# Hybrid attention and gated-MLP block with merge gates and final normalisation

A Trainium2 kernel in Tile, and a series of changes to it. Each change is traced through the code, then its result is given.

The kernel runs one block on a 1024 by 1024 input. It projects q, k and v, builds a spatially mixed MLP branch in `vm`, and computes softmax attention, with operands split into a high part and a residual. The middle part makes 64 `scores` calls in the order of `hs`, five ahead of `mix`. Each call subtracts the row maximum, applies `Exp`, splits the result into fp16 halves and transposes them by DMA into `T16[j, qt]` on two `ptr` slots; `mix` multiplies these by `vS` into `og[j]`, and the `fill_a`, `fill_b` and `fill_u` steps of `plan` run between. Afterwards the gates, projections, output matmuls and the final RMS normalisation follow, ordered by tracked tile dependencies and by the slots of each tag.

## The inputs

The reference program's inputs, by name, type and shape:

~~~text
x: float32 [1, 1024, 1024]
norm_gain: float32 [1, 1024]
w_in: float32 [1, 1024, 4864]
q_gain: float32 [1, 64]
k_gain: float32 [1, 64]
w_proj_attn: float32 [1, 512, 1024]
ln_v_gain: float32 [1, 512]
ln_v_bias: float32 [1, 512]
w_spatial: float32 [1, 8, 128, 128]
b_spatial: float32 [1, 8, 128]
w_proj_gmlp: float32 [1, 512, 1024]
b_merge: float32 [1, 2, 1024]
w_out: float32 [1, 1024, 1024]
final_gain: float32 [1024]
~~~

## The kernel

This version passes the check below.

~~~python
import math
from contextlib import ExitStack
import concourse.bass as bass
import concourse.tile as tile
from concourse import mybir
from concourse.masks import make_identity
from concourse._compat import with_exitstack
F32 = mybir.dt.float32
F32R = mybir.dt.float32r
F16 = mybir.dt.float16
AF = mybir.ActivationFunctionType
ALU = mybir.AluOpType
AX = mybir.AxisListType
P = 128
NT = 8
D = 1024
EPS = 1e-6
PSCALE = 32768.0
VSCALE = 16384.0
QKMAX = 32768.0
GELU_C = math.sqrt(2.0 / math.pi)
W_VIN, W_Q, W_KV, W_TR, W_PROJ, W_OUT = 0, 4, 8, 10, 38, 46
C_GAIN, C_BM, C_LNG, C_LNB, C_BSP, C_QG, C_QGS, C_KG, C_KGS, C_COS, C_SIN, C_END = (
    0, 8, 24, 28, 32, 544, 608, 672, 736, 800, 1312, 1824)
@with_exitstack
def hybrid_block_kernel(
    ctx: ExitStack,
    tc: tile.TileContext,
    x: bass.AP,
    xT: bass.AP,
    wall: bass.AP,
    cst: bass.AP,
    fgr: bass.AP,
    wsp: bass.AP,
    out: bass.AP,
):
    nc = tc.nc
    act, dve, pool, pe = nc.scalar, nc.vector, nc.gpsimd, nc.tensor
    sb = ctx.enter_context(tc.tile_pool(name="sb", bufs=1))
    ps = ctx.enter_context(tc.tile_pool(name="ps", bufs=1, space=bass.MemoryType.PSUM))
    NWARM = 10
    NWE = (act, act)
    NWL = (dve, dve)
    BUFS = {"xh": 8, "xl": 8, "T16": 4, "vS": 1, "P": 2, "p16": 2, "og": 2, "rB": 1, "gg": 6}
    def t4(tag, name, dt=F32, shape=(P, 1024)):
        return sb.tile(list(shape), dt, tag=tag, bufs=BUFS[tag], name=name)
    def t2(name, dt=F32):
        return sb.tile([P, 512], dt, tag="t2", bufs=4, name=name)
    def t8(tag, bufs, name, dt=F32R):
        return sb.tile([P, 2, 1024], dt, tag=tag, bufs=bufs, name=name)
    def junk(name):
        return ps_o(name)
    def small(name, n=1):
        return sb.tile([P, n], F32, tag=f"sm{n}", bufs=8 if n == 1 else 3, name=name)
    def const(shape, name, dt=F32):
        return sb.tile(shape, dt, tag=name, bufs=1, name=name)
    def ps_s(name):
        return ps.tile([P, 1024], F32, tag="S", bufs=3, name=name)
    def ps_o(name):
        return ps.tile([P, 512], F32, tag="o", bufs=1, name=name)
    def ps_z(name):
        return ps.tile([P, 512], F32, tag="z", bufs=1, name=name)
    def ps_oz(i, name):
        return (ps_z if i % 2 else ps_o)(name)
    def H(h):
        return slice(512 * h, 512 * h + 512)
    def C(c):
        return slice(128 * c, 128 * c + 128)
    def heads(ap):
        return ap.rearrange("p (h d) -> p h d", d=64)
    mhalf = const([P, 16], "mhalf")
    dve.memset(mhalf, -0.5)
    mscale = const([P, 1], "mscale")
    dve.memset(mscale, 2.0 ** -28)
    warm = const([P, 1], "warm")
    act.activation(warm, mhalf[:, 0:1], AF.Exp)
    cs = const([P, C_BSP], "cs")
    gain = cs[:, C_GAIN:C_GAIN + 8]
    ident = t2("ident")[:, 0:P]
    make_identity(nc, ident)
    identr = const([P, P], "identr", F32R)
    dve.tensor_copy(identr, ident)
    kT8 = sb.tile([P, 8, 1024], F16, tag="kT", bufs=1, name="kT8")
    kT, identh = kT8[:, 0:4, :], kT8[:, 4, 0:P]
    dve.tensor_copy(identh, ident)
    ones = t2("ones")[:, 0:P]
    dve.memset(ones, 1.0)
    def hi_part(eng, hi, raw):
        if eng is pool:
            pool.tensor_scalar(out=hi, in0=raw, scalar1=1.0, scalar2=1.0, op0=ALU.mult, op1=ALU.mult)
        elif eng is act:
            act.copy(hi, raw)
        else:
            dve.tensor_copy(hi, raw)
    def split(hi, lo, raw, eng, eng_lo=dve):
        hi_part(eng, hi, raw)
        eng_lo.tensor_tensor(out=lo, in0=raw, in1=hi if hi.dtype == F16 else hi.bitcast(F32), op=ALU.subtract)
    def load_w(i, half, tag="wraw", bufs=4):
        raw = sb.tile([P, 512], F32, tag=tag, bufs=bufs, name=f"wraw{i}{half}")
        nc.sync.dma_start(out=raw, in_=wall[i, :, H(half)])
        return raw
    def stream_w(i, half, eng=pool, eng_lo=dve):
        raw = load_w(i, half)
        hi = sb.tile([P, 512], F32R, tag="wh", bufs=3, name=f"wh{i}{half}")
        lo = sb.tile([P, 512], F32R, tag="wl", bufs=3, name=f"wl{i}{half}")
        split(hi, lo, raw, eng, eng_lo)
        return hi, lo
    def power_rstd(dst, ssq, n, inv):
        dve.tensor_scalar(out=dst, in0=ssq, scalar1=inv, scalar2=EPS, op0=ALU.mult, op1=ALU.add)
        pool.tensor_tensor(out=dst, in0=dst, in1=mhalf[:, 0:n], op=ALU.pow)
    warmp = ps_z("warmp")
    for i in range(NWARM):
        pe.matmul(warmp[:, 0:P], ones, ones, start=True, stop=True)
    xh, xl = [], []
    def first_w(j):
        nc.sync.dma_start(out=wr[:, 256 * j:256 * j + 256], in_=wall[W_KV, :, 256 * j:256 * j + 256])
    def load_x(dt):
        raw = t4("T16", f"xraw{dt}")
        hi = t4("xh", f"xh{dt}", F32R)
        lo = t4("xl", f"xl{dt}", F32R)
        cuts = [slice(0, 256), slice(256, 512), H(1)] if dt == 0 else [H(0), H(1)] if dt < 3 else [slice(0, 1024)]
        for i, r in enumerate(cuts):
            nc.sync.dma_start(out=raw[:, r], in_=xT[C(dt), r])
            if dt == 0 and i == 0:
                nc.scalar.dma_start(out=cs, in_=cst[:, 0:C_BSP])
            if dt == 0 and i != 1:
                first_w(i // 2)
        for r in cuts:
            act.activation(hi[:, r], raw[:, r], AF.Copy, scale=gain[:, dt:dt + 1])
            dve.scalar_tensor_tensor(out=lo[:, r], in0=raw[:, r], scalar=gain[:, dt:dt + 1], in1=hi[:, r].bitcast(F32),
                                     op0=ALU.mult, op1=ALU.subtract)
        xh.append(hi)
        xl.append(lo)
        return raw
    ssx = const([P, NT], "ssx")
    def add_square(tt):
        xn = t4("og", f"xn{tt}")
        nc.sync.dma_start(out=xn, in_=x[C(tt), :])
        act.activation(xn, xn, AF.Square, accum_out=ssx[:, tt:tt + 1])
    def mm3(o, ah, al, bh, bl, start, stop):
        pe.matmul(o, ah, bh, start=start, stop=False)
        pe.matmul(o, ah, bl, start=False, stop=False)
        pe.matmul(o, al, bh, start=False, stop=stop)
    kvs = [ps_s(f"kv{b}") for b in range(2)]
    kvb = [s[:, H(h)] for s in kvs for h in range(2)]
    for i in range(4):
        for j in range(2):
            dt = 2 * i + j
            if dt == 0:
                wh = sb.tile([P, 512], F32R, tag="wh", bufs=3, name="whk0")
                wl = sb.tile([P, 512], F32R, tag="wl", bufs=3, name="wlk0")
                wr = sb.tile([P, 512], F32, tag="wraw", bufs=4, name="wrawk0")
            raw = load_x(dt)
            if i == 0:
                r = slice(256 * j, 256 * j + 256)
                split(wh[:, r], wl[:, r], wr[:, r], act)
            elif j == 0:
                wh, wl = stream_w(W_KV + i // 2, i % 2, act)
            r = slice(256 * j, 256 * j + 256)
            for tt in range(NT):
                o = kvb[tt // 2][:, 256 * (tt % 2):256 * (tt % 2) + 256]
                mm3(o, xh[dt][:, C(tt)], xl[dt][:, C(tt)], wh[:, r], wl[:, r],
                    dt == 0 and tt % 2 == 0, dt == 7 and tt % 2 == 1)
    kn = t4("T16", "kn")
    vn = t4("T16", "vn")
    for b in range(4):
        src = kvb[b].rearrange("p (t e) -> p t e", e=256)
        r = slice(256 * b, 256 * b + 256)
        act.copy(kn[:, r].rearrange("p (t e) -> p t e", e=128), src[:, :, 0:128])
        dve.tensor_copy(vn[:, r].rearrange("p (t e) -> p t e", e=128), src[:, :, 128:256])
    def nat_weights(first, dts, between=None):
        ws = []
        for dt in dts:
            raw = load_w(first + dt // 2, dt % 2)
            if dt % 2 == 0:
                hi = t4("P" if dt < 4 else "p16", f"nh{first}{dt}", F32R)
            if dt % 4 == 0:
                lo = t8("ptr", 2, f"nl{first}{dt}")
            l = lo[:, dt % 4 // 2, H(dt % 2)]
            split(hi[:, H(dt % 2)], l, raw, NWE[dt % 2], NWL[dt % 2])
            ws.append((hi[:, H(dt % 2)], l))
            if between is not None:
                between(dt)
        return ws
    def nat_group(name, g, ws):
        sp = ps_s(f"{name}{g}")
        for dt in range(8):
            for k in range(2):
                c = C(2 * g + k)
                mm3(sp[:, H(k)], xh[dt][:, c], xl[dt][:, c], ws[dt][0], ws[dt][1], dt == 0, dt == 7)
        return sp
    wv = nat_weights(W_VIN, range(8), add_square)
    ssp = ps_z("ssx")
    gsq = small("gsq")
    gs = const([P, NT], "gs")
    act.activation(gs, gain, AF.Square, accum_out=gsq)
    pe.matmul(ssp[:, 16:17], ones, gsq, start=True, stop=True)
    gsc = const([P, 6], "gsc")
    dve.tensor_scalar(out=gsc[:, 0:1], in0=ssp[:, 16:17], scalar1=2.0 ** -16, scalar2=1e-30, op0=ALU.mult, op1=ALU.add)
    pool.tensor_tensor(out=gsc[:, 0:1], in0=gsc[:, 0:1], in1=mhalf[:, 0:1], op=ALU.pow)
    dve.reciprocal(gsc[:, 1:2], gsc[:, 0:1])
    dve.tensor_scalar(out=gs, in0=gain, scalar1=gsc[:, 0:1], scalar2=None, op0=ALU.mult)
    rstd = const([P, NT], "rstd")
    power_rstd(rstd, ssx, NT, 1.0 / D)
    bmh = const([P, 16], "bmh")
    dve.tensor_scalar(out=bmh, in0=cs[:, C_BM:C_BM + 16], scalar1=0.5, scalar2=None, op0=ALU.mult)
    rstdh = const([P, NT], "rstdh")
    dve.tensor_scalar(out=rstdh, in0=rstd, scalar1=0.5, scalar2=None, op0=ALU.mult)
    rsq = const([P, NT], "rsq")
    dve.tensor_tensor(out=rsq, in0=rstd, in1=rstd, op=ALU.mult)
    wsh = t4("og", "wsh", F32R)
    wsl = t4("og", "wsl", F32R)
    wsr = []
    for h in range(2):
        raw = sb.tile([P, 512], F32, tag="wraw", bufs=4, name=f"wspr{h}")
        wsr.append(raw)
        nc.sync.dma_start(out=raw, in_=wsp[:, H(h)])
        split(wsh[:, H(h)], wsl[:, H(h)], raw, act)
    bsp = t2("bsp")
    nc.sync.dma_start(out=bsp, in_=cst[:, C_BSP:C_BSP + 512])
    bterm = sb.tile([P, 4, 128], F32, tag="wraw", bufs=4, name="bterm")
    for h in range(2):
        pt = ps_o(f"wsum{h}")
        pe.matmul(pt, ones, wsr[h], start=True, stop=True)
        for t in (2 * h, 2 * h + 1):
            for g2 in range(2):
                rows = slice(64 * g2, 64 * g2 + 64)
                dve.scalar_tensor_tensor(
                    out=bterm[rows, t, :], in0=pt[rows, C(2 * (t % 2) + g2)], scalar=cs[rows, C_LNB + t:C_LNB + t + 1],
                    in1=bsp[rows, C(t)], op0=ALU.mult, op1=ALU.add)
    def gelu_of_half(w, t):
        act.activation(t, w, AF.Square, scale=2.0)
        dve.scalar_tensor_tensor(out=t, in0=t, scalar=1.0 / 0.044715, in1=w, op0=ALU.add, op1=ALU.mult)
        act.activation(t, t, AF.Tanh, scale=2.0 * GELU_C * 0.044715)
        dve.scalar_tensor_tensor(out=t, in0=t, scalar=1.0, in1=w, op0=ALU.add, op1=ALU.mult)
    def v_post(c, w):
        g = t2(f"vg{c}")
        gelu_of_half(w, g)
        st = small(f"st{c}", 6)
        dve.bn_stats(st, g)
        mv = small(f"mv{c}", 2)
        dve.bn_aggr(mv, st)
        rs = small(f"rs{c}")
        power_rstd(rs, mv[:, 1:2], 1, 1.0)
        dve.tensor_scalar(out=g, in0=g, scalar1=mv[:, 0:1], scalar2=rs, op0=ALU.subtract, op1=ALU.mult)
        vh = sb.tile([P, 512], F32R, tag="wh", bufs=3, name=f"vh{c}")
        vl = sb.tile([P, 512], F32R, tag="wl", bufs=3, name=f"vl{c}")
        split(vh, vl, g, act)
        return vh, vl
    def spatial(c, vhl):
        vh, vl = vhl
        pt = ps_s(f"sp{c}")
        for t in range(4):
            r = slice(256 * t, 256 * t + 256)
            mm3(pt[:, r], vh[:, C(t)], vl[:, C(t)], wsh[:, r], wsl[:, r], True, True)
        p3 = pt.rearrange("p (k i) -> p k i", k=4)
        for g2 in range(2):
            rows = slice(64 * g2, 64 * g2 + 64)
            act.copy(vm[rows, :, C(c)], p3[rows, :, C(g2)])
    def head_norm(src, tmp, t0, n, name):
        act.activation(tmp, src, AF.Square)
        f = small(name, 16)
        f3 = f.rearrange("p (t h) -> p t h", t=n)
        bc = [P, n, 16 // n]
        dve.tensor_reduce(out=f, in_=heads(tmp), axis=AX.X, op=ALU.add)
        dve.tensor_tensor(out=f3, in0=f3, in1=rsq[:, t0:t0 + n, None].broadcast_to(bc), op=ALU.mult)
        power_rstd(f, f, 16, 1.0 / 64)
        dve.tensor_tensor(out=f3, in0=f3, in1=rstd[:, t0:t0 + n, None].broadcast_to(bc), op=ALU.mult)
        dve.tensor_tensor(out=heads(src), in0=heads(src), in1=f[:, :, None].broadcast_to([P, 16, 64]), op=ALU.mult)
    def rope(src, tmp, A, B, n, nh):
        for k in range(n if nh > 2 else nh):
            def pick(ap, shared):
                v = ap.rearrange("p (t h a b c) -> p t h a b c", t=n, h=nh, a=2, b=2)
                return v[:, k] if nh > 2 else v[:, :, k]
            s5, t5 = pick(src, False), pick(tmp, False)
            b5 = B.rearrange("p t (a b c) -> p t a b c", a=2, b=2)
            b5 = b5[:, k:k + 1] if nh > 2 else b5
            for b in range(2):
                dve.tensor_tensor(out=t5[:, :, :, b, :], in0=s5[:, :, :, 1 - b, :],
                                   in1=b5[:, :, :, b, :].broadcast_to([P, 8, 2, 16]), op=ALU.mult)
        s4 = src.rearrange("p (t h d) -> p t h d", t=n, h=nh)
        dve.tensor_tensor(out=s4, in0=s4, in1=A[:, :, None, :].broadcast_to([P, n, nh, 64]), op=ALU.mult)
        dve.tensor_tensor(out=src, in0=src, in1=tmp, op=ALU.add)
    def q_post(g, qst):
        tmp = t4(("rB", "rB", "T16", "T16")[g], f"qtmp{g}")
        head_norm(qst, tmp, 2 * g, 2, f"qf{g}")
        rope(qst, tmp, Aq[:, 2 * g:2 * g + 2], Bq[:, 2 * g:2 * g + 2], 2, 8)
        q4 = qst.rearrange("p (t h d) -> p t h d", h=8, d=64)
        for k in range(2):
            tt = 2 * g + k
            qs = t4("og", f"qs{tt}", F16).rearrange("p (h d) -> p h d", d=128)
            act.copy(qs[:, :, 0:64], q4[:, k])
            dve.tensor_tensor(out=qs[:, :, 64:128], in0=q4[:, k], in1=qs[:, :, 0:64], op=ALU.subtract)
            full = ps.tile([P, 2, 1024], F16, tag="S", bufs=3, name=f"qtp{tt}") if QTP[g] == "s" else None
            for hh in range(2):
                if full is not None:
                    pt = full[:, hh, 0:512]
                else:
                    pt = ps.tile([P, 512], F16, tag=QTP[g][hh], bufs=1, name=f"qtp{tt}{hh}")
                for h in range(4):
                    pe.transpose(pt[:, C(h)], qs[:, 4 * hh + h, :], identh)
                for i in range(2):
                    act.copy(qT[2 * hh + i][:, :, C(tt)],
                             pt[:, 256 * i:256 * i + 256].rearrange("p (h t) -> p h t", t=128))
    QTP = ("oz", "oo", "s", "s")
    vm = sb.tile([P, 4, 1024], F32, tag="vm", bufs=1, name="vm")
    vst = {}
    def v_group(g):
        sp = nat_group("v", g, wv)
        for k in range(2):
            c = 2 * g + k
            if c % 4 == 0:
                vst["t"] = t8("qT", 4, f"vst{c}", F32)
            vst[c] = vst["t"][:, c % 4 // 2, H(c % 2)]
            act.activation(vst[c], sp[:, H(k)], AF.Copy, scale=rstdh[:, c:c + 1])
    def v_finish(g):
        for c in (2 * g, 2 * g + 1):
            spatial(c, v_post(c, vst[c]))
    v_group(0)
    v_group(1)
    v_group(2)
    v_finish(0)
    v_group(3)
    v_finish(1)
    ktmp = t4("T16", "ktmp")
    rtk = t8("qT", 4, "rtk", F32)
    tq = t4("T16", "tabq")
    tabq = [tq[:, H(i)] for i in range(2)]
    nc.sync.dma_start(out=rtk[:, 0, :], in_=cst[:, C_COS:C_END])
    gq = t2("gq")
    nc.sync.dma_start(out=gq[:, 0:256], in_=cst[:, C_QG:C_QG + 256])
    gsz = gsc[:, 2:6]
    for i in range(2):
        dve.tensor_reduce(out=gsz[:, i:i + 1], in_=gq[:, 128 * i:128 * i + 64], axis=AX.X, op=ALU.max,
                          apply_absolute_value=True)
    dve.tensor_scalar(out=gsz[:, 2:3], in0=gsz[:, 0:1], scalar1=gsz[:, 1:2], scalar2=1e-30, op0=ALU.mult, op1=ALU.max)
    pool.tensor_tensor(out=gsz[:, 2:3], in0=gsz[:, 2:3], in1=mhalf[:, 0:1], op=ALU.pow)
    dve.tensor_scalar(out=gsz[:, 3:4], in0=gsz[:, 2:3], scalar1=QKMAX / math.sqrt(32.0), scalar2=1.0,
                      op0=ALU.mult, op1=ALU.min)
    dve.tensor_scalar(out=gsz[:, 2:3], in0=gsz[:, 2:3], scalar1=gsz[:, 3:4], scalar2=1.0 / math.sqrt(8.0),
                      op0=ALU.mult, op1=ALU.mult)
    for i in range(2):
        dve.tensor_scalar(out=gq[:, C(i)], in0=gq[:, C(i)], scalar1=gsz[:, 2:3], scalar2=gsz[:, 1 - i:2 - i],
                          op0=ALU.mult, op1=ALU.mult)
    for tab, o in (((rtk[:, 1, H(0)], rtk[:, 1, H(1)]), 128), (tabq, 0)):
        for half in range(2):
            dve.tensor_tensor(
                out=heads(tab[half]), in0=heads(rtk[:, 0, H(half)]),
                in1=gq[:, None, o + 64 * half:o + 64 * half + 64].broadcast_to([P, 8, 64]),
                op=ALU.mult)
    Aq, Bq = (heads(t) for t in tabq)
    Ak, Bk = (heads(rtk[:, 1, H(i)]) for i in range(2))
    vS = sb.tile([P, 8, 2, 128], F16, tag="vS", bufs=1, name="vS")
    v3 = vn.rearrange("p (t e) -> p t e", e=128)
    dve.tensor_tensor(out=v3, in0=v3, in1=rstd[:, :, None].broadcast_to([P, 8, 128]), op=ALU.mult)
    vscr = t2("vscr")
    vab, dgv, vinv = (vscr[:, C(i)] for i in range(3))
    e2 = vscr[:, 384:448]
    dve.tensor_reduce(out=vab, in_=vn.rearrange("p (t e) -> p e t", e=128), axis=AX.X, op=ALU.max,
                      apply_absolute_value=True)
    vmx = small("vmx")
    pt = ps_o("vabT")
    pe.transpose(pt[:, 0:P], vab, identr.bitcast(F32))
    dve.tensor_reduce(out=vmx, in_=pt[:, 0:P], axis=AX.X, op=ALU.max)
    dve.tensor_scalar(out=vmx, in0=vmx, scalar1=1e-30, scalar2=None, op0=ALU.max)
    dve.tensor_scalar(out=dgv, in0=identr.bitcast(F32), scalar1=vmx, scalar2=None, op0=ALU.mult)
    pt = ps_z("vmxB")
    pe.matmul(pt[:, 0:P], ones, dgv, start=True, stop=True)
    dve.reciprocal(vinv, pt[:, 0:P])
    dve.tensor_tensor(out=e2, in0=identr[:, 0:64].bitcast(F32), in1=identr[:, 64:128].bitcast(F32), op=ALU.add)
    dve.tensor_tensor(out=vab.rearrange("p (v d) -> p v d", v=2), in0=pt[:, 0:P].rearrange("p (v d) -> p v d", v=2),
                      in1=e2[:, None, :].broadcast_to([P, 2, 64]), op=ALU.mult)
    vsc = const([P, 2], "vsc")
    dve.tensor_reduce(out=vsc, in_=vab.rearrange("p (v d) -> p v d", v=2), axis=AX.X, op=ALU.add)
    dve.tensor_scalar(out=vsc, in0=vsc, scalar1=1.0 / (PSCALE * VSCALE), scalar2=None, op0=ALU.mult)
    dve.tensor_tensor(out=v3, in0=v3, in1=vinv[:, None, :].broadcast_to([P, 8, 128]), op=ALU.mult)
    v4 = vn.rearrange("p (t h d) -> p t h d", h=2, d=64)
    act.activation(vS[:, :, :, 0:64], v4, AF.Copy, scale=VSCALE)
    dve.scalar_tensor_tensor(out=vS[:, :, :, 64:128], in0=v4, scalar=VSCALE, in1=vS[:, :, :, 0:64],
                             op0=ALU.mult, op1=ALU.subtract)
    head_norm(kn, ktmp, 0, 8, "kf")
    rope(kn, ktmp, Ak, Bk, 8, 2)
    k16 = t4("T16", "k16", F16, (P, 2048))
    khl = [k16[:, 0:1024], k16[:, 1024:2048]]
    split(khl[0], khl[1], kn, act)
    for t2k in range(4):
        pt = ps.tile([P, 512], F16, tag="oz"[t2k % 2], bufs=1, name=f"ktp{t2k}")
        for s in range(2):
            for k in range(2):
                pe.transpose(pt[:, C(2 * s + k)], khl[s][:, C(2 * t2k + k)], identh)
        p3 = pt.rearrange("p (s k) -> p s k", s=2)
        for v in range(2):
            for half in range(2):
                dst = kT[64 * half:64 * half + 64, 2 * v:2 * v + 2, 256 * t2k:256 * t2k + 256]
                src = p3[64 * v:64 * v + 64]
                if half == v:
                    dve.tensor_copy(dst, src)
                else:
                    act.copy(dst, src)
    wq = nat_weights(W_Q, range(8))
    qsts = {}
    def q_group(g):
        sp = nat_group("q", g, wq)
        qsts[g] = t4("T16", f"qst{g}")
        act.copy(qsts[g], sp)
    q_group(0)
    v_finish(2)
    q_group(1)
    v_finish(3)
    qT2 = [sb.tile([P, 2, 2, 1024], F16, tag="qT", bufs=4, name=f"qT{i}") for i in range(2)]
    qT = [qT2[j // 2][:, j % 2] for j in range(4)]
    q_post(0, qsts[0])
    q_group(2)
    q_post(1, qsts[1])
    q_group(3)
    rB = t4("rB", "rB")
    for hh in range(2):
        dg = t2(f"dg{hh}")
        for k in range(4):
            tt = 4 * hh + k
            dve.tensor_scalar(out=dg[:, C(k)], in0=identr.bitcast(F32), scalar1=rstdh[:, tt:tt + 1], scalar2=None, op0=ALU.mult)
        if hh == 0:
            rp = ps_s("rb")
        pe.matmul(rp[:, H(hh)], ones, dg, start=True, stop=True)
    act.copy(rB, rp)
    for t in range(4):
        m3 = vm[:, t, :].rearrange("p (c i) -> p c i", i=128)
        dve.scalar_tensor_tensor(out=m3, in0=m3, scalar=cs[:, C_LNG + t:C_LNG + t + 1],
                                 in1=bterm[:, t:t + 1, :].broadcast_to([P, 8, 128]),
                                 op0=ALU.mult, op1=ALU.add)
    def z_mm(o, ws, h, dts=range(8)):
        for dt in dts:
            wh, wl = ws[dt // 4]
            pe.matmul(o, wh[:, C(dt % 4)], xh[dt][:, H(h)], start=(dt == 0), stop=False)
            pe.matmul(o, wh[:, C(dt % 4)], xl[dt][:, H(h)], start=False, stop=False)
            pe.matmul(o, wl[:, C(dt % 4)], xh[dt][:, H(h)], start=False, stop=(dt == 7))
    def silu2(zp, h, name):
        w = t2(f"{name}w")
        dve.tensor_tensor(out=w, in0=zp, in1=rB[:, H(h)], op=ALU.mult)
        t = t2(f"{name}t")
        act.activation(t, w, AF.Tanh)
        dve.scalar_tensor_tensor(out=t, in0=t, scalar=1.0, in1=w, op0=ALU.add, op1=ALU.mult)
        return t
    FB = (ps_z,)
    nfill = []
    def fill_bank(name):
        nfill.append(name)
        return FB[len(nfill) - 1](name) if len(nfill) <= len(FB) else ps_z(name)
    def fill_u(et, h, ws):
        zp = fill_bank(f"u{et}{h}")
        z_mm(zp, ws, h)
        w = t2(f"uw{et}{h}")
        dve.tensor_tensor(out=w, in0=zp, in1=rB[:, H(h)], op=ALU.mult)
        t = t2(f"ut{et}{h}")
        gelu_of_half(w, t)
        pool.tensor_tensor(out=vm[:, et, H(h)], in0=vm[:, et, H(h)], in1=t, op=ALU.mult)
    def fill_b(et, h, ws):
        zp = fill_bank(f"gb{et}{h}")
        z_mm(zp, ws, h)
        t = silu2(zp, h, f"gb{et}{h}")
        pool.tensor_tensor(out=vm[:, et, H(h)], in0=vm[:, et, H(h)], in1=t, op=ALU.mult)
    og, gat = {}, {}
    def fill_a(et, h, ws):
        zp = fill_bank(f"ga{et}{h}")
        z_mm(zp, ws, h)
        t = silu2(zp, h, f"ga{et}{h}")
        if et % 2 == 0 and h == 0:
            w = t8("qT", 4, f"gat{et}", F32)
            for i in range(2):
                gat[et // 2, i] = w[:, :, H(i)]
        dve.scalar_tensor_tensor(out=gat[et // 2, h][:, et % 2, :], in0=t, scalar=vsc[:, et // 2:et // 2 + 1],
                                 in1=og[et][:, H(h)], op0=ALU.mult, op1=ALU.mult)
    T16 = {}
    WENG = (act, pool)
    GSP = (act, act)
    GLO = (dve, dve, dve, dve)
    PTAG = ("T16", "P", "P")
    QTAG = ("T16", "p16", "p16")
    LATE = (1, 5)
    PMIN, QMIN = 12, 12
    def scores(j, qt, h):
        sp = ps_s(f"s{j}{qt}{h}")
        v = j // 2
        qs = qT[j][:, h, C(qt)]
        for hf in range(2):
            pe.matmul(sp[:, H(hf)], qs, kT[:, 2 * v, H(hf)], start=True, stop=False)
            pe.matmul(sp[:, H(hf)], qs, kT[:, 2 * v + 1, H(hf)], start=False, stop=True)
        nm = small(f"nm{j}{qt}{h}")
        dve.tensor_reduce(out=nm, in_=sp, axis=AX.X, op=ALU.max, negate=True)
        n = 16 * j + 2 * qt + h
        Pt = t4(PTAG[n % len(PTAG)] if n >= PMIN else "P", f"P{j}{qt}{h}")
        rsum = small(f"rsum{j}{qt}{h}")
        act.activation(Pt, sp, AF.Exp, bias=nm, accum_out=rsum)
        ri = small(f"ri{j}{qt}{h}")
        act.mul(ri, rsum, 1.0 / PSCALE)
        dve.reciprocal(ri, ri)
        p16 = t4(QTAG[n % len(QTAG)] if n >= QMIN else "p16", f"p16{j}{qt}{h}", F16, (P, 2048))
        hi, lo = p16[:, 0:1024], p16[:, 1024:2048]
        act.activation(hi, Pt, AF.Copy, scale=ri)
        dve.scalar_tensor_tensor(out=lo, in0=Pt, scalar=ri, in1=hi, op0=ALU.mult, op1=ALU.subtract)
        if h == 0:
            T16[j, qt] = sb.tile([P, 2, 16, 128], F16, tag="ptr", bufs=2, name=f"T{j}{qt}")
        nc.sync.dma_start_transpose(T16[j, qt][:, h], p16)
    def mix(j, qt):
        v = j // 2
        ot = ps_o(f"o{j}{qt}")
        T = T16[j, qt]
        for kt in range(8):
            for p in range(2):
                pe.matmul(ot[:, 0:256], vS[:, kt, v, :], T[:, :, 8 * p + kt, :],
                          start=(kt == 0 and p == 0), stop=(kt == 7 and p == 1))
        o2 = sb.tile([64, 256], F32, tag="o2", bufs=1, name=f"o2{j}{qt}")
        act.copy(o2, ot[64:128, 0:256])
        if qt == 0:
            og[j] = t4("og", f"og{j}")
        for h in range(2):
            dve.tensor_tensor(out=og[j][64 * h:64 * h + 64, C(qt)], in0=ot[0:64, C(h)], in1=o2[:, C(h)], op=ALU.add)
    order = ["u2", "a0", "u0", "b1", "u1", "u3", "a1", "b0", "b2", "b3", "a2", "a3"]
    halves = [(o[0], int(o[1]), h) for o in order for h in range(2)]
    ramp = 2
    steps = len(halves) - ramp
    plan = {}
    last = 0
    for i, (k, et, h) in enumerate(halves[ramp:]):
        last = max(last, i * 32 // steps, 8 * et + 4 * h + 3 if k == "a" else 0)
        plan.setdefault(31 if i == steps - 1 else last, []).append((k, et, h))
    hs = [(j, qt, h) for j in range(4) for qt in range(NT) for h in range(2)]
    ws = {}
    base = {"a": 0, "u": 4, "b": 8}
    fill = {"a": fill_a, "u": fill_u, "b": fill_b}
    def run_fill(k, et, h):
        if h == 0:
            ws[k, et] = [stream_w(W_TR + base[k] + et, i, *WENG) for i in range(2)]
        fill[k](et, h, ws[k, et])
    ahead = 5
    for n in range(ahead):
        scores(*hs[n])
    late = {LATE[0]: 2, LATE[1]: 3}
    for i, f in enumerate(halves[:ramp]):
        run_fill(*f)
        if i in late:
            q_post(late[i], qsts[late[i]])
    for n in range(32):
        if ramp + n in late:
            q_post(late[ramp + n], qsts[late[ramp + n]])
        for m in (2 * n + ahead, 2 * n + ahead + 1):
            if m < 64:
                scores(*hs[m])
        mix(*hs[2 * n][:2])
        for f in plan.get(n, []):
            run_fill(*f)
    gmh = sb.tile([P, 4, 1024], F32R, tag="kT", bufs=1, name="gmh")
    gml = []
    for et in range(4):
        gml.append(t4("xl", f"gml{et}", F32R))
        split(gmh[:, et, :], gml[et], vm[:, et, :], GSP[et % 2], GLO[et])
    y_hi = sb.tile([P, 4, 1024], F32, tag="vm", bufs=1, name="y47")
    ys = [t4(("P", "p16")[dt // 2], f"y{dt}") if dt < 4 else y_hi[:, dt - 4, :] for dt in range(8)]
    def proj_b(dt):
        yp = ps_s(f"yb{dt}")
        hi, lo = stream_w(W_PROJ + dt, 1, act, dve)
        for h in range(2):
            for et in range(4):
                mm3(yp[:, H(h)], hi[:, C(et)], lo[:, C(et)], gmh[:, et, H(h)], gml[et][:, H(h)], et == 0, et == 3)
        act.copy(ys[dt], yp)
    def make_forms(q, n, alloc, B, e_sub, e_hi, e_lo):
        count = [0]
        def put(key, raw):
            i = count[0]
            count[0] += 1
            hi, lo = alloc(key, i)
            split(hi, lo, raw, e_hi[i % len(e_hi)], e_lo[i % len(e_lo)])
            for j in range(n):
                B.setdefault(key, []).append((hi[:, j, :], lo[:, j, :]))
        def sub(i, dst, u, v):
            e_sub[i].tensor_tensor(out=dst, in0=u, in1=v, op=ALU.subtract)
        put("11", q[0, 0])
        sub(0, q[0, 0], q[0, 1], q[0, 0])
        put("T1", q[0, 0])
        put("22", q[1, 1])
        sub(1, q[0, 1], q[1, 1], q[0, 1])
        sub(2, q[1, 1], q[1, 1], q[0, 0])
        put("T3", q[0, 1])
        put("T2", q[1, 1])
        put("21", q[1, 0])
        sub(3, q[1, 0], q[1, 0], q[1, 1])
        put("T4", q[1, 0])
    nscale = []
    def unit_scale(ss, n, name):
        nscale.append(name)
        pt = ps_oz(len(nscale), f"us{name}")
        for i in range(n):
            pe.matmul(pt[:, 0:1], mscale.broadcast_to([P, P]), ss[:, i:i + 1], start=(i == 0), stop=(i == n - 1))
        sc = sb.tile([P, 2], F32, tag="sc", bufs=3, name=f"sc{name}")
        act.copy(sc[:, 1:2], pt[:, 0:1])
        pool.tensor_scalar(out=sc[:, 1:2], in0=sc[:, 1:2], scalar1=1.0, scalar2=1e-30, op0=ALU.mult, op1=ALU.add)
        pool.tensor_tensor(out=sc[:, 0:1], in0=sc[:, 1:2], in1=mhalf[:, 0:1], op=ALU.pow)
        pool.tensor_tensor(out=sc[:, 1:2], in0=sc[:, 1:2], in1=sc[:, 0:1], op=ALU.mult)
        pool.tensor_scalar(out=sc[:, 1:2], in0=sc[:, 1:2], scalar1=gsc[:, 1:2], scalar2=1.0, op0=ALU.mult, op1=ALU.mult)
        return sc
    def split16(hi, lo, raw, sc, how):
        if how == "dve":
            act.activation(hi, raw, AF.Copy, scale=sc[:, 0:1])
            dve.scalar_tensor_tensor(out=lo, in0=raw, scalar=sc[:, 0:1], in1=hi, op0=ALU.mult, op1=ALU.subtract)
        else:
            act.activation(raw, raw, AF.Copy, scale=sc[:, 0:1])
            split(hi, lo, raw, pool if how == "pool" else act, pool)
    def seven(name, n, w, B, c, weights):
        def product(key, raw):
            hi, lo = weights(key, raw)
            bank = ps_s(f"{name}{key}")[:, H(0)]
            for j in range(n):
                mm3(bank, hi[:, C(j)], lo[:, C(j)], *B[key][j], j == 0, j == n - 1)
            return bank
        def add(dst, bank, other):
            dve.tensor_tensor(out=dst, in0=bank, in1=other, op=ALU.add)
        a11, a12, a21, a22, s1, s2 = w
        p1 = t2(f"p1{name}")
        act.copy(p1, product("11", a11))
        add(c[0][0], product("21", a12), p1)
        add(c[0][1], product("T2", s2), p1)
        dve.tensor_tensor(out=s2, in0=a12, in1=s2, op=ALU.subtract)
        add(c[1][0], product("T3", a21), c[0][1])
        o = product("T1", s1)
        add(c[1][1], o, c[1][0])
        add(c[0][1], o, c[0][1])
        add(c[0][1], product("22", s2), c[0][1])
        yield
        add(c[1][0], product("T4", a22), c[1][0])
        yield
    def sums(a11, a12, a21, a22, s1, s2):
        dve.tensor_tensor(out=s1, in0=a21, in1=a22, op=ALU.add)
        dve.tensor_tensor(out=s2, in0=s1, in1=a11, op=ALU.subtract)
        dve.tensor_tensor(out=a21, in0=a11, in1=a21, op=ALU.subtract)
        return a11, a12, a21, a22, s1, s2
    GPW = "dve"
    GGTAGS = "xl xl xl rB"
    GAT = ("xh", "xh", "xh", "xh", "kT", "kT", "xl")
    W16B = 4
    WHB = 3
    YB = 2
    XT = ("xh", "xh", "xh", "xh")
    XFTAGS = "ptr og og vS ptr T16 T16 T16 T16 xl xl xl"
    WPL = (dve, dve)
    ASUB = (dve, dve, dve, dve)
    AHI = (act, act)
    ALO = (dve, dve)
    XSUB = (dve, dve, dve, dve)
    XHI = (act, act)
    XLO = (dve, dve)
    XCS = (0, 1, 3, 5)
    EARLY = 2
    MORDER = "w0 g0 w1 g1 w2 A a0 g2 w3 g3 w4 a1 g4 w5 g5 w6 a2 g6 w7 a3 o g7"
    gk = []
    def g_tile(key, i):
        if GAT[i] == "kT":
            if not gk:
                t = sb.tile([P, 4, 2, 512], F32R, tag="kT", bufs=1, name="gk")
                gk.extend(t[:, k] for k in range(4))
            return gk.pop(0), gk.pop(0)
        return [t4(GAT[i], f"gf{key}{p}", F32R).rearrange("p (j t) -> p j t", j=2) for p in range(2)]
    XB, xraw, xfn = {}, {}, []
    XFT = XFTAGS.split()
    def load_chunk(j):
        for dt in (j, j + 4):
            xraw[dt] = t4(XT[j], f"xraw{dt}")
            nc.sync.dma_start(out=xraw[dt], in_=xT[C(dt), :])
    def x_chunk(j):
        q = {}
        for r in range(2):
            dt = j + 4 * r
            for h in range(2):
                t = q[r, h] = xraw[dt][:, None, H(h)]
                dve.scalar_tensor_tensor(out=xraw[dt][:, H(h)], in0=xraw[dt][:, H(h)], scalar=gs[:, dt:dt + 1],
                                         in1=rB[:, H(h)], op0=ALU.mult, op1=ALU.mult)
        def xf_tile(key, i):
            if not xfn:
                tag = XFT.pop(0)
                if tag == "ptr":
                    t = sb.tile([P, 4, 2, 1, 512], F16, tag="ptr", bufs=2, name=f"xf{key}{j}")
                else:
                    t = t4(tag, f"xf{key}{j}", F16, (P, 2048)).rearrange("p (n f k t) -> p n f k t", n=2, f=2, k=1)
                xfn.extend(t[:, n] for n in range(t.shape[1]))
            t = xfn.pop(0)
            return t[:, 0], t[:, 1]
        make_forms(q, 1, xf_tile, XB, XSUB, XHI, XLO)
    for j in range(2):
        load_chunk(j)
    for dt in range(8):
        proj_b(dt)
        if dt in XCS:
            j = XCS.index(dt)
            x_chunk(j)
            if j + 2 < 4:
                load_chunk(j + 2)
    def halves_of(t):
        return [t[:, H(0)], t[:, H(1)]]
    def proj_pair(i, b, G, dst):
        r0, r1 = load_w(W_PROJ + 2 * i, b), load_w(W_PROJ + 2 * i + 1, b)
        s12 = t2(f"ps{b}{i}")
        w = sums(r0[:, 0:256], r0[:, 256:512], r1[:, 0:256], r1[:, 256:512], s12[:, 0:256], s12[:, 256:512])
        count = [0]
        def weights(key, raw):
            t = sb.tile([P, 2, 256], F32R, tag="wh", bufs=WHB, name=f"wp{b}{i}{key}")
            split(t[:, 0], t[:, 1], raw, act, WPL[count[0] % len(WPL)])
            count[0] += 1
            return t[:, 0], t[:, 1]
        for _ in seven(f"y{b}{i}", 2, w, G, [halves_of(d) for d in dst], weights):
            pass
    def pair_weights(dt):
        t = t8("qT", 4, f"graw{dt}", F32)
        nc.sync.dma_start(out=t[:, 0, :], in_=wall[W_TR + 20 + dt])
        nc.sync.dma_start(out=t[:, 1, :], in_=wall[W_TR + 12 + dt])
        a21, a22, a11, a12 = (t[:, k, H(h)] for k in range(2) for h in range(2))
        ss = small(f"gss{dt}", 4)
        for i, t in enumerate((a21, a22, a11, a12)):
            act.activation(junk(f"gsq{dt}{i}"), t, AF.Square, accum_out=ss[:, i:i + 1])
        sc = unit_scale(ss, 4, f"g{dt}")
        return sums(a11, a12, a21, a22, t2(f"s1{dt}"), t2(f"s2{dt}")), sc
    def pair(dt, w, sc):
        def weights(key, raw):
            t = sb.tile([P, 2, 512], F16, tag="wl", bufs=3, name=f"wg{dt}{key}")
            split16(t[:, 0], t[:, 1], raw, sc, GPW)
            return t[:, 0], t[:, 1]
        ga, gb = (t4(GGT.pop(0), f"g{k}{dt}") for k in "ab")
        it = seven(f"g{dt}", 4, w, XB, [halves_of(ga), halves_of(gb)], weights)
        next(it)
        act.activation(ga, ga, AF.Tanh, bias=bmh[:, dt:dt + 1], scale=sc[:, 1:2])
        next(it)
        act.activation(gb, gb, AF.Tanh, bias=bmh[:, 8 + dt:9 + dt], scale=sc[:, 1:2])
        return ga, gb
    GGT = GGTAGS.split() * 16
    def merge(dt, ga, gb, ya):
        dve.scalar_tensor_tensor(out=ga, in0=ga, scalar=1.0, in1=ya, op0=ALU.add, op1=ALU.mult)
        dve.scalar_tensor_tensor(out=ys[dt], in0=gb, scalar=1.0, in1=ys[dt], op0=ALU.add, op1=ALU.mult)
        dve.tensor_tensor(out=ys[dt], in0=ys[dt], in1=ga, op=ALU.add)
    gates, GA, pws, yas = {}, {}, {}, {}
    yhl, who = {}, []
    wor, who4 = [], []
    def load_out():
        for dt in range(8):
            raw = t4("xh", f"wor{dt}")
            nc.sync.dma_start(out=raw, in_=wall[W_OUT + dt])
            wor.append(raw)
    def out_weight(dt):
        if dt == 0:
            who4.append(sb.tile([P, 4, 1024], F32R, tag="kT", bufs=1, name="who"))
        if dt < 2:
            hi, lo = who4[0][:, 2 * dt, :], who4[0][:, 2 * dt + 1, :]
        else:
            hi, lo = (t4(t, f"wo{dt}{k}", F32R) for k, t in enumerate(WOT[dt - 2].split()))
        act.copy(hi, wor[dt])
        dve.tensor_tensor(out=lo, in0=wor[dt], in1=hi.bitcast(F32), op=ALU.subtract)
        who.append((hi, lo))
    WOT = ("xl xl", "xh xh", "xh xh", "og og", "xh xh", "xh vS")
    def split_y(dt):
        if dt < 4:
            t = t8("qT", 4, f"yhl{dt}")
            hi, lo = t[:, 0, :], t[:, 1, :]
        elif dt < 6:
            t = t8("ptr", 2, f"yhl{dt}")
            hi, lo = t[:, 0, :], t[:, 1, :]
        else:
            hi, lo = (t4("T16", f"y{k}{dt}", F32R) for k in "hl")
        act.activation(hi, ys[dt], AF.Copy, scale=0.5)
        dve.scalar_tensor_tensor(out=lo, in0=ys[dt], scalar=0.5, in1=hi.bitcast(F32), op0=ALU.mult, op1=ALU.subtract)
        yhl[dt] = hi, lo
    def try_merge(dt):
        if dt in gates and dt in yas:
            merge(dt, *gates.pop(dt), yas.pop(dt))
    for step in MORDER.split():
        i = int(step[1:] or 0)
        if step[0] == "w":
            pws[i] = pair_weights(i)
        elif step == "A":
            make_forms(gat, 2, g_tile, GA, ASUB, AHI, ALO)
        elif step == "o":
            load_out()
            for dt in range(EARLY):
                out_weight(dt)
                split_y(dt)
        elif step[0] == "g":
            gates[i] = pair(i, *pws.pop(i))
            try_merge(i)
        elif step[0] == "a":
            t = t8("qT", 4, f"ya{i}", F32)
            for k in range(2):
                yas[2 * i + k] = t[:, k, :]
            proj_pair(i, 0, GA, [yas[2 * i], yas[2 * i + 1]])
            for k in range(2):
                try_merge(2 * i + k)
    def finish(tt):
        xn = xr[tt]
        rs = small(f"rs{tt}")
        sq = t4("xl", f"sq{tt}")
        act.activation(sq, xn, AF.Square, accum_out=rs)
        dve.tensor_scalar(out=rs, in0=rs, scalar1=1.0 / D, scalar2=EPS, op0=ALU.mult, op1=ALU.add)
        pool.tensor_tensor(out=rs, in0=rs, in1=mhalf[:, 0:1], op=ALU.pow)
        dve.scalar_tensor_tensor(out=xn, in0=xn, scalar=rs, in1=fg, op0=ALU.mult, op1=ALU.mult)
        nc.sync.dma_start(out=out[C(tt), :], in_=xn)
    def finish_last(tt, h, o, ss):
        xn, y = xr[tt], sqy[:, 1, :]
        dve.tensor_tensor(out=xn[:, H(h)], in0=o, in1=xn[:, H(h)], op=ALU.add)
        act.activation(sqy[:, 0, H(h)], xn[:, H(h)], AF.Square, accum_out=ss[:, h:h + 1])
        if h == 0:
            dve.tensor_scalar(out=ss[:, 2:3], in0=ss[:, 0:1], scalar1=1.0 / D, scalar2=EPS, op0=ALU.mult, op1=ALU.add)
        else:
            dve.scalar_tensor_tensor(out=ss[:, 2:3], in0=ss[:, 1:2], scalar=1.0 / D, in1=ss[:, 2:3],
                                     op0=ALU.mult, op1=ALU.add)
        dve.tensor_tensor(out=y[:, H(h)], in0=xn[:, H(h)], in1=fg[:, H(h)], op=ALU.mult)
        if h == 0:
            return
        pool.tensor_tensor(out=ss[:, 3:4], in0=ss[:, 2:3], in1=mhalf[:, 0:1], op=ALU.pow)
        act.activation(y[:, H(0)], y[:, H(0)], AF.Copy, scale=ss[:, 3:4])
        nc.scalar.dma_start(out=out[C(tt), H(0)], in_=y[:, H(0)])
        dve.tensor_scalar(out=y[:, H(1)], in0=y[:, H(1)], scalar1=ss[:, 3:4], scalar2=None, op0=ALU.mult)
        nc.sync.dma_start(out=out[C(tt), H(1)], in_=y[:, H(1)])
    for dt in range(EARLY, 8):
        out_weight(dt)
        split_y(dt)
    xr = [t4(tag, f"xr{i}") for i, tag in enumerate("P P p16 p16 rB".split())]
    xr4 = sb.tile([P, 4, 1024], F32, tag="vm", bufs=1, name="xr4")
    xr += [xr4[:, i, :] for i in range(3)]
    for i in range(8):
        nc.sync.dma_start(out=xr[i], in_=x[C(i), :])
    fg = t4("xl", "fg")
    nc.sync.dma_start(out=fg, in_=fgr)
    sqy = t8("qT", 4, "sqy", F32)
    sums = small("sums", 4)
    def out_mm(sp, tt, dt, h):
        (yh, yl), (ph, pl) = yhl[dt], who[dt]
        mm3(sp, yh[:, C(tt)], yl[:, C(tt)], ph[:, H(h)], pl[:, H(h)], dt == 0, dt == 7)
    FIRST = 3
    sps = [ps_s(f"out{tt}") for tt in range(FIRST)]
    for dt in range(8):
        for tt in range(FIRST):
            for h in range(2):
                out_mm(sps[tt][:, H(h)], tt, dt, h)
    for tt in range(FIRST, 7):
        sps.append(ps_s(f"out{tt}"))
        for h in range(2):
            for dt in range(8):
                out_mm(sps[tt][:, H(h)], tt, dt, h)
    last = [ps_oz(h, f"out7{h}") for h in range(2)]
    for h in range(2):
        for dt in range(8):
            out_mm(last[h], 7, dt, h)
    for tt in range(7):
        dve.tensor_tensor(out=xr[tt], in0=sps[tt], in1=xr[tt], op=ALU.add)
        finish(tt)
    for h in range(2):
        finish_last(7, h, last[h], sums)
def _layout(a):
    import numpy as np
    f = np.float32
    x = a["x"][0]
    w = a["w_in"][0]
    def nat(cols, per):
        m = w[:, cols].reshape(8 // per, per, 128, -1).transpose(0, 2, 1, 3)
        return m.reshape(8 // per, 128, 1024)
    tr = np.concatenate([w[:, 768:1792], w[:, 2304:4864]], axis=1)
    tr = tr.reshape(8, 128, 28, 128).transpose(2, 1, 0, 3).reshape(28, 128, 1024)
    pj = np.stack([a["w_proj_attn"][0], a["w_proj_gmlp"][0]])
    pj = pj.reshape(2, 4, 128, 8, 128).transpose(3, 2, 0, 1, 4).reshape(8, 128, 1024)
    wall = np.concatenate([nat(slice(1792, 2304), 2), nat(slice(0, 512), 2), nat(slice(512, 768), 4),
                           tr, pj, a["w_out"][0].reshape(8, 128, 1024)])
    t = np.arange(1024)
    inv = f(10000.0) ** (-np.arange(0, 32, 2, dtype=f) / f(32))
    ra = (t // 64).astype(f)[:, None] * inv
    ca = (t % 64).astype(f)[:, None] * inv
    cos = np.concatenate([np.cos(ra), np.cos(ra), np.cos(ca), np.cos(ca)], axis=1)
    sin = np.concatenate([-np.sin(ra), np.sin(ra), -np.sin(ca), np.sin(ca)], axis=1)
    cos, sin = (m.astype(f).reshape(8, 128, 64).transpose(1, 0, 2).reshape(128, 512) for m in (cos, sin))
    def swap(g):
        return g.reshape(2, 2, 16)[:, ::-1].reshape(64)
    def rep(v):
        return np.broadcast_to(v, (128,) + v.shape).reshape(128, -1)
    qg, kg = a["q_gain"][0], a["k_gain"][0]
    bs = np.repeat(a["b_spatial"][0].reshape(4, 2, 128), 64, axis=1).transpose(1, 0, 2).reshape(128, 512)
    cst = np.concatenate([
        a["norm_gain"][0].reshape(8, 128).T, a["b_merge"][0].reshape(16, 128).T,
        a["ln_v_gain"][0].reshape(4, 128).T, a["ln_v_bias"][0].reshape(4, 128).T, bs,
        rep(qg), rep(swap(qg)), rep(kg), rep(swap(kg)), cos, sin], axis=1)
    wsp = a["w_spatial"][0].transpose(2, 0, 1).reshape(128, 1024)
    arrays = [x, x.T, wall, cst, rep(a["final_gain"]), wsp]
    return [np.ascontiguousarray(v) for v in arrays]
_NAMES = ["x", "xT", "wall", "cst", "fgr", "wsp"]
def kernel(**inputs):
    import numpy as _np
    import concourse.bacc as _bacc
    import concourse.tile as _tile
    from concourse import mybir as _mybir
    from concourse.bass_utils import run_bass_kernel_spmd as _run
    ins = {k: _np.asarray(v) for k, v in inputs.items()}
    nc = _bacc.Bacc("TRN2", target_bir_lowering=False, num_devices=1, dynamic_dma_scratch_size=1024)
    arrays, args = {}, []
    for name, a in zip(_NAMES, _layout(ins)):
        arrays[f"in_{name}_dram"] = a
        args.append(nc.dram_tensor(f"in_{name}_dram", a.shape, _mybir.dt.from_np(a.dtype), kind="ExternalInput").ap())
    args.append(nc.dram_tensor("out_0_dram", (1024, 1024), _mybir.dt.float32, kind="ExternalOutput").ap())
    with _tile.TileContext(nc, schedule_with_timeline_sim=True) as tc:
        hybrid_block_kernel(tc, *args)
    r = _run(nc, [arrays], core_ids=[0])
    return r.results[0]["out_0_dram"].reshape(1, 1024, 1024)
~~~

## The check

Each version is built for the chip and then run in the instruction-level simulator with its race detector on. The run must end, and the outputs must be finite and agree with the reference within bounds. A version can fail by a data race (a PSUM bank conflict among them), a semaphore race, a deadlock, NaN or inf, wrong values, a read of memory that it has not written, or a refusal by the build. The simulator fills memory that was never written with NaN and refuses most reads of bytes that still belong to an earlier tile. Tile gives a tile its slot at its first write; tiles of one tag take their slots in the order in which the code first writes them, while other ready work may be reordered; a deadlock over slots is found when the kernel is built.

## Change 1, to the kernel above

~~~diff
--- before.py
+++ after.py
@@ -504,17 +504,16 @@
     def mix(j, qt):
         v = j // 2
         ot = ps_o(f"o{j}{qt}")
-        T = T16[j, qt]
-        for kt in range(8):
-            for p in range(2):
-                pe.matmul(ot[:, 0:256], vS[:, kt, v, :], T[:, :, 8 * p + kt, :],
-                          start=(kt == 0 and p == 0), stop=(kt == 7 and p == 1))
-        o2 = sb.tile([64, 256], F32, tag="o2", bufs=1, name=f"o2{j}{qt}")
-        act.copy(o2, ot[64:128, 0:256])
         if qt == 0:
             og[j] = t4("og", f"og{j}")
-        for h in range(2):
-            dve.tensor_tensor(out=og[j][64 * h:64 * h + 64, C(qt)], in0=ot[0:64, C(h)], in1=o2[:, C(h)], op=ALU.add)
+        parts = [(kt, vl, p) for kt in range(8) for vl, p in ((0, 0), (1, 0), (0, 1))]
+        for k in range(2):
+            T = T16[j, qt + k]
+            for n, (kt, vl, p) in enumerate(parts):
+                for h in range(2):
+                    pe.matmul(ot[64 * h:64 * h + 64, C(k)], vS[:, kt, v, 64 * vl:64 * vl + 64], T[:, h, 8 * p + kt, :],
+                              start=(n == 0), stop=(n == len(parts) - 1))
+        act.copy(og[j][:, 128 * qt:128 * qt + 256], ot[:, 0:256])
     order = ["u2", "a0", "u0", "b1", "u1", "u3", "a1", "b0", "b2", "b3", "a2", "a3"]
     halves = [(o[0], int(o[1]), h) for o in order for h in range(2)]
     ramp = 2
@@ -546,7 +545,8 @@
         for m in (2 * n + ahead, 2 * n + ahead + 1):
             if m < 64:
                 scores(*hs[m])
-        mix(*hs[2 * n][:2])
+        if n % 2:
+            mix(*hs[2 * n - 2][:2])
         for f in plan.get(n, []):
             run_fill(*f)
     gmh = sb.tile([P, 4, 1024], F32R, tag="kT", bufs=1, name="gmh")
~~~

`mix` now handles two query tiles per call at odd `n`, accumulates each head into its own partition half of `ot` without the low-by-low product, and copies the result to `og` directly instead of through `o2`. Two things are to be checked: whether each accumulation group in `ot` keeps its sums when another group starts, and whether two `ptr` slots suffice for the `T16` tiles each `mix` reads.

`ot` is one `[P, 512]` F32 bank, and each matmul writes `ot[64 * h:64 * h + 64, C(k)]`: `h = 0` covers partitions 0 to 63, `h = 1` covers 64 to 127. "PSUM — Partial Sum Buffer" in the Trainium skill states that a start clears written-bits, not data, across the bank in the quadrants written, and that groups in different quadrants are independent. The two heads are open together in quadrants 0-1 and 2-3. Matmuls into one bank stay in code order, so `k = 1` starts after all 24 parts of `C(0)`; the bits it clears are finished with, and the data stays for `act.copy`. Every sum survives.

At odd `n`, `mix` reads tiles `n - 1` and `n`, filled by score calls `2n - 2` to `2n + 1`. Call `2n + 2` first writes tile `n + 1` and waits for tile `n - 1`. The releasing `mix` needs inputs that come earlier in `ptr`, `P`, `p16` and `T16`. Two slots hold the pair, later calls wait, and no circle forms.

Verdict: it passes the check.

Result: the version passed the check.

## Change 2, to the kernel above

~~~diff
--- before.py
+++ after.py
@@ -81,7 +81,8 @@
     identr = const([P, P], "identr", F32R)
     dve.tensor_copy(identr, ident)
     kT8 = sb.tile([P, 8, 1024], F16, tag="kT", bufs=1, name="kT8")
-    kT, identh = kT8[:, 0:4, :], kT8[:, 4, 0:P]
+    kT = kT8[:, 0:4, :]
+    identh = const([P, P], "identh", F16)
     dve.tensor_copy(identh, ident)
     ones = t2("ones")[:, 0:P]
     dve.memset(ones, 1.0)
~~~

The half-precision identity `identh` moves out of the spare rows of `kT8` into a constant tile of its own, and `kT` stays a view of `kT8`. Two things are to be checked: whether the SBUF pool has room in each partition for `identh` beside all the other tags, and whether `kT8`, without its early write, still takes the single `kT` slot before any read of `kT`.

Per partition, the 4 KiB tags `xh` 8, `xl` 8, `T16` 4, `vS` 1, `P` 2, `p16` 2, `og` 2 and `rB` 1 take 28 slots, 112 KiB. `t2` 8, `ptr` 16, `qT` 32, `vm` 16, `kT` 16, `wraw` 8, `wh` 6, `wl` 6 and `o2` 1 KiB raise this to 221 KiB, 226,304 bytes. The other `const` tiles, `sc` and the `small` tags, padded to 32 bytes a slot, add 1,888. `identh` adds 256 bytes, and `kT8` keeps its `[P, 8, 1024]` shape, so nothing is given back: 228,448 bytes.

"SBUF — State Buffer" in the Trainium skill gives 224 KiB active per partition, less the DMA descriptor scratch. With `dynamic_dma_scratch_size=1024` that leaves no more than 228,352 bytes. The sum without `identh`, 228,192, lies under this; with it the pool is at least 96 bytes over and cannot be placed.

`kT8` would take its slot at the `ktp` copies into `dst`, ahead of the first `scores`. That place holds, but the build stops at the pool.

Verdict: the build refuses it.

Result: the version was refused by the build.

~~~text
ValueError: Not enough space for pool "sb" with 223.09375 kb per partition, max_allocated=0 in MemoryType.SB. There was 222.8740234375 kb per partition left
  Pool allocated at kernel.py:39
  line 903, in kernel: hybrid_block_kernel(tc, *args)
~~~

## Change 3, to the kernel above

~~~diff
--- before.py
+++ after.py
@@ -546,7 +546,8 @@
         for m in (2 * n + ahead, 2 * n + ahead + 1):
             if m < 64:
                 scores(*hs[m])
-        mix(*hs[2 * n][:2])
+        if n % 2:
+            mix(*hs[2 * n - 2][:2])
         for f in plan.get(n, []):
             run_fill(*f)
     gmh = sb.tile([P, 4, 1024], F32R, tag="kT", bufs=1, name="gmh")
~~~

The loop now calls `mix` only at odd `n`, passing the query tile of the preceding even step, while the body of `mix` stays as it was. Two things are to be checked: whether every column block `C(qt)` of `og[j]` is written before `fill_a` reads it, and whether the `T16` tiles still rotate through the two `ptr` slots with each one consumed before its slot is reused.

One call of `mix(j, qt)` writes one column block, `og[j][64 * h:64 * h + 64, C(qt)]` for both `h`. At odd `n` the call passes `hs[2 * n - 2][:2]`, whose query tile is even: tile 0 at `n = 1`, tile 2 at `n = 3`. For `fill_a(0, 0)` the `plan` entry is `max(0, 0, 3)`, so it runs at `n = 3`, after that second `mix`. It reads `in1=og[et][:, H(h)]`, columns 0 to 511 of `og[0]`, of which only `C(0)` and `C(2)` have been written.

The `og` tag has two slots, and the tiles before `og[0]` are `qs4` and `qs5` from `q_post(2)`. `og[0]` takes the slot of `qs4`, the first one freed. `C(1)` and `C(3)` still hold its fp16 bytes, so the read touches an earlier tile's memory; a chip would multiply the gate by query data.

In `ptr`, even tiles are released by `mix` and odd ones after their own transposes. That rotation does not stall; the break is at `og`.

Verdict: it reads memory that it has not written, or goes out of bounds.

Result: the version read memory that it had not written, or went out of bounds.

~~~text
RuntimeError: Attempt to read data for sbuf tensor og0_1707 (id: 245) accessed memory that's potentially conflicting with
  - qs4_1586 (line 46, id: 220)
~~~

## Change 4, on top of change 1

~~~diff
--- before.py
+++ after.py
@@ -81,7 +81,8 @@
     identr = const([P, P], "identr", F32R)
     dve.tensor_copy(identr, ident)
     kT8 = sb.tile([P, 8, 1024], F16, tag="kT", bufs=1, name="kT8")
-    kT, identh = kT8[:, 0:4, :], kT8[:, 4, 0:P]
+    kT = kT8[:, 0:4, :]
+    identh = const([P, P], "identh", F16)
     dve.tensor_copy(identh, ident)
     ones = t2("ones")[:, 0:P]
     dve.memset(ones, 1.0)
@@ -545,8 +546,8 @@
         for m in (2 * n + ahead, 2 * n + ahead + 1):
             if m < 64:
                 scores(*hs[m])
-        if n % 2:
-            mix(*hs[2 * n - 2][:2])
+            if n % 2 and m % 2:
+                mix(*hs[2 * n - 2][:2])
         for f in plan.get(n, []):
             run_fill(*f)
     gmh = sb.tile([P, 4, 1024], F32R, tag="kT", bufs=1, name="gmh")
~~~

`identh` becomes a constant tile outside `kT8`, and the paired `mix` call moves inside the inner loop, after the odd `m` and before the even one. Two things are to be checked: whether `identh` fits in SBUF beside the tags that remain, and whether each pair of query tiles is mixed exactly once, also when `m` is 64 or more, after its `scores` and before the `fill_a` that reads it.

In the version it starts from, `mix` has no `o2` tile, so the 1 KiB `o2` tag is gone. The large tags then take 220 KiB, 225,280 bytes, and the small padded ones 1,888. `identh` adds 128 F16 values, 256 bytes, for 227,424. The kernel at the top, which builds, takes 228,192 bytes with `o2` and without the constant `identh`, and this sum stays 768 below that.

The inner loop takes `m = 2n + 5`, odd, and `m = 2n + 6`, even, so `n % 2 and m % 2` holds once per odd `n`: 16 calls covering tiles 0-1 to 30-31. The test stands outside `if m < 64`, so at `n = 31`, `m = 67` still mixes tiles 30 and 31, whose last score call, 63, ran at `n = 29`. Each `mix` needs calls up to `2n + 1`, already issued. `plan` places `fill_a(et, h)` no earlier than step `8 * et + 4 * h + 3`, the odd step that mixes its last pair, and fills follow the inner loop. Two `ptr` slots hold each pair, with later transposes waiting for its release.

Verdict: it passes the check.

Result: the version passed the check.
